# A change to a kernel

A Trainium2 kernel in Tile for eight cores. Each change is traced through the code before it is run; then its result is given, and at the end why.

## The inputs

From the reference program:

~~~python
D_MODEL = 1024
BATCH = 1
SEQ = 128
DEPTH = 2
DEC_BATCH = 1
DEC_SEQ = 512
PAST_LEN = 128
GRID_W = 64
POOL_WINDOWS = (2, 4, 8, 16)
POOL_WIDTH = D_MODEL // 4
POOL_GROUP = POOL_WIDTH // len(POOL_WINDOWS)
HEAD_DIM = 64
N_HEADS = (D_MODEL // 2) // HEAD_DIM
N_KV_HEADS = 2
GQA_GROUP = N_HEADS // N_KV_HEADS
ATTN_WIDTH = N_HEADS * HEAD_DIM
KV_WIDTH = N_KV_HEADS * HEAD_DIM
WINDOW = 128
BLOCK = 128
ROPE_THETA = 10000.0
HY_WIDTH = D_MODEL - POOL_WIDTH - ATTN_WIDTH
HY_ORDER = 2
HY_EMB_DIM = 33
HY_FILTER_HIDDEN = 64
HY_MOD_SHIFT = 0.05
D_FF = 2816
IN_WIDTH = POOL_WIDTH + ATTN_WIDTH + 2 * KV_WIDTH + (HY_ORDER + 1) * HY_WIDTH
N_MOD = 9
NORM_EPS = 1e-6
NEG_INF = -1e30
kernel_name = "hybrid_pool_swa_hyena_diffusion_step"
F32 = jnp.float32
~~~

## The kernel

This version passes the check below. Parts that the changes do not touch are left out, as marked.

~~~python
import math
import numpy as np
import ml_dtypes
import concourse.bass as bass
import concourse.tile as tile
from concourse import mybir
BF = mybir.dt.bfloat16
HF = mybir.dt.float16
F32 = mybir.dt.float32
I32 = mybir.dt.int32
ALU = mybir.AluOpType
ACT = mybir.ActivationFunctionType
AX = mybir.AxisListType
ALL = ("core_a", "core_b", "hbm")
# ... lines 15 to 21 stand in the diff
        "c_ctx": (ALL,),
        "ada_w": (None, ALL, None),
        "ffn_wg": (None, None, None, ALL),
# ... lines 25 to 40 stand in the diff
    T["ones"] = np.full((128, 128), 1.0 / 1024).astype(bf16)
    T["epsr"] = np.full((1, 256), 1.0).astype(bf16)
    q = np.arange(128)[:, None]
    kk = np.arange(128)[None, :]
    m = np.zeros((128, 2, 128), np.float32)
    m[:, 0] = np.where(kk >= q, 0.0, -1e30)
    m[:, 1] = np.where(kk <= q, 0.0, -1e30)
    T["mask"] = m.reshape(128, 256).astype(bf16)
    t = np.arange(512)
    inv = 10000.0 ** (-np.arange(16) / 16.0)
    cos = np.zeros((512, 64))
# ... lines 52 to 59 left out
    band = np.zeros((4, 128, 4, 144), np.float32)
    bandp = np.zeros((4, 128, 128), np.float32)
    for g, win in enumerate((2, 4, 8, 16)):
        for L in (512, 128):
            P = np.zeros((L, L))
            for o in range(L):
                lo, hi = max(o - win // 2, 0), min(o + win // 2, L)
# ... lines 67 to 77 left out
    for L, nm in ((512, "dft"), (128, "dftp")):
# ... lines 79 to 81 left out
        S = np.sin(ang)
        S[:, 0] = (-1.0) ** np.arange(L)
        full = np.stack([C, S, S.T]).reshape(3, L // 128, 128, L).transpose(2, 0, 1, 3).reshape(128, -1)
        T[nm] = full.astype(bf16)
    z = []
    tr = []
    for L in (512, 128):
        tt = np.linspace(0.0, 1.0, L, dtype=np.float32)[:, None].astype(np.float64)
        f = np.linspace(1e-4, 15.0, 16, dtype=np.float32)[None, :].astype(np.float64)
        w = 2.0 * math.pi * np.arange(L)[:, None] / L
        z.append(np.concatenate([tt, np.cos(f * w), -np.sin(f * w)], axis=1))
        tr.append(tt[:, 0])
    z = np.concatenate(z, axis=0).T.astype(np.float32)
    zhi = z.astype(bf16)
    zlo = (z - zhi.astype(np.float32)).astype(bf16)
    T["zt"] = np.concatenate([zhi, zlo], axis=0)
# ... lines 98 to 104 stand in the diff
    def __init__(self, name, cond, chunk, idx):
        self.name, self.cond, self.chunk, self.idx = name, cond, chunk, idx
        self.prio = 0
# ... lines 108 to 115 stand in the diff
    grp = nc.s_assert_within(pid >> 1, 0, 3, skip_runtime_bounds_check_because=because)
    kvh = nc.s_assert_within(pid >> 2, 0, 1, skip_runtime_bounds_check_because=because)
    from contextlib import ExitStack
    with ExitStack() as es:
        cst = es.enter_context(tc.sbuf_pool(name="cst", bufs=1))
        wk = es.enter_context(tc.sbuf_pool(name="wk", bufs=2))
        ps = es.enter_context(tc.psum_pool(name="ps", bufs=2))
        def mx(shape, dt=F32, name="mx"):
            return ps.tile(shape, dt, name=name, tag="mx", bufs=4)
        def load(shape, dt, name, src, eng=None, tag=None, bufs=1, pool=None, **kw):
            t_ = (pool or cst).tile(shape, dt, name=name, tag=tag or name, bufs=bufs)
            (eng or SY).dma_start(out=t_[:] if "o" not in kw else kw["o"](t_), in_=src)
            return t_
        flip = [0]
        def evac(out, in_, scale=None, bias=None):
            flip[0] ^= 1
            if flip[0]:
                if scale is None and bias is None:
                    S.copy(out, in_)
                else:
                    S.activation(out, in_, ACT.Identity, scale=1.0 if scale is None else scale, bias=0.0 if bias is None else bias)
            else:
                if scale is None and bias is None:
                    V.tensor_copy(out, in_)
                elif bias is None:
# ... lines 141 to 157 stand in the diff
                inc = cc.remote_dma_broadcast_einops(out, in_, remote_sem=recv, rearrange=rearrange, repeat=repeat)
                cc.wait_inc(recv, inc, acquire=[out])
# ... lines 160 to 176 stand in the diff
        V.memset(st2[:], 0.0)
        SY.dma_start(out=st1[0:72, :], in_=ins["ada_b"][0].rearrange("(r f) -> r f", f=128))
        SY.dma_start(out=st1[72:120, :], in_=ins["norm_w"].rearrange("l i (r f) -> (l i r) f", f=128))
        wts = {}
        def load_ffn(l, i):
            g_ = cst.tile([128, 8, 352], BF, name=f"wg{l}{i}", tag="wg", bufs=2)
# ... lines 183 to 220 stand in the diff
                SY.dma_start(out=st2[r0 + 1:r0 + 2, 64 * h:64 * h + 64].rearrange("o (d c) -> o d c", d=2), in_=ins["hy_decay"][l:l + 1, :, bass.ds(pid * 32, 32)])
            SY.dma_start(out=st2[r0 + 2:r0 + 3, 0:64].rearrange("o (d c) -> o d c", d=2), in_=ins["hy_bias"][l:l + 1, :, bass.ds(pid * 32, 32)])
# ... lines 223 to 239 stand in the diff
        for h in range(2):
            SY.dma_start(out=fw1[33 * h:33 * h + 33], in_=ins["hy_f_w1"].rearrange("l a b -> a l b"))
# ... lines 242 to 274 stand in the diff
        V.tensor_copy(col1[:], pt[:, 0:120])
        modv = {}
        SSt, SHt, GGt = {}, {}, {}
        def mod_stage(l, j0, j1, nm, bias_col):
# ... lines 279 to 281 left out
            for j in range(n * 8):
                PE.matmul(mp[:, 2 * j:2 * j + 2], ada[l][:, (j0 * 8 + j) * 128:(j0 * 8 + j + 1) * 128], scb[:], start=True, stop=True)
# ... lines 284 to 295 left out
            for j in range(j0, j1):
                i, kind = divmod(j, 3)
                src = mm[:, j - j0]
                if kind == 0:
                    SHt[l, i] = src
                elif kind == 1:
                    t_ = cst.tile([128, 8, 2], F32, name=f"ss{l}{i}")
                    V.scalar_tensor_tensor(t_[:], src, 1.0, col1[:, 72 + (l * 3 + i) * 8:72 + (l * 3 + i) * 8 + 8].unsqueeze(2).to_broadcast([128, 8, 2]), ALU.add, ALU.mult)
                    SSt[l, i] = t_
                else:
                    if i != 1:
                        t_ = cst.tile([128, 8, 2], F32, name=f"gg{l}{i}")
# ... lines 308 to 312 left out
        class Emitter:
# ... lines 314 to 321 left out
            def rel(self, n=1):
                self.live -= n
            def set(self, name, delay=0.0):
                self.ev[name] = self.t + delay
            def run(self):
                while self.tasks:
# ... lines 328 to 356 left out
                    if "unlock" in o:
                        del self.held[o["unlock"]]
                    if "prio" in o:
                        k[0] = o["prio"]
                    for e in o.get("set", ()):
                        self.ev[e] = k[2]
        em = Emitter()
# ... lines 364 to 370 stand in the diff
                    S.activation(junk[:], s.xt[:], ACT.Square, accum_out=ss[:, a:a + 1])
                else:
# ... lines 373 to 380 stand in the diff
            yield 0, 1.2 + 0.4 * k, {"set": [("xn", s.name) for s in group]}
        def start_stream(s):
            yield 0, 0, {"need": [("xn", s.name)] + ([] if s.idx < 1 else [("mod", 0, 0)]), "mx": 0 if s.idx < 1 else 2}
            xn = s.xn
            h = wk.tile([128, 8, 128], HF, name="h" + s.name, bufs=1)
            pp = [ps.tile([128, 4, 128], BF, name="xtp", tag="dn" if s.idx < 1 else "mx", bufs=2 if s.idx < 1 else 4) for _ in range(2)]
            for d in range(8):
                PE.transpose(pp[d // 4][:, d % 4, :], xn[:, 128 * d:128 * d + 128], ident[:])
            yield 0.6, 0.1, {"need": [("mod", 0, 0)]}
# ... lines 390 to 395 left out
            if s.idx >= 1:
                em.rel(2)
            yield 0, 1.0
        def send(s, snd, banks, g):
            for e in range(4):
                S.activation(snd[:, :, e, :], banks[0][:, e, :].rearrange("p (r j) -> p r j", r=8), ACT.Identity, scale=g[:, e, s.cond:s.cond + 1], bias=0.0)
            V.tensor_tensor(snd[:, :, 4:8, :].rearrange("p r d j -> p d r j"), banks[1][:].rearrange("p d (r j) -> p d r j", r=8),
                            g[:, 4:8, s.cond:s.cond + 1].unsqueeze(3).to_broadcast([128, 4, 8, 16]), ALU.mult)
# ... lines 404 to 410 stand in the diff
                for f in range(3):
                    m = 128 if f < 2 else 96
                    for k in range(8):
                        PE.matmul(acc[0:m, f, :], w_[:, k, 128 * f:128 * f + m], s.h(k), start=(k == 0), stop=(k == 7))
# ... lines 415 to 426 stand in the diff
                    m = 128 if f < 2 else 96
                    for e in range(4):
                        d = 4 * b + e
                        PE.matmul(banks[b][:, e, :], wd_[0:m, f, 128 * d:128 * d + 128], hm[0:m, f, :], start=(f == 0 and e == 0), stop=(f == 2), skip_group_check=True)
# ... lines 431 to 434 left out
        def exchange(s, l, i):
            base = s.prio
            yield 0, 0, {"need": ["own"]}
            rcv = wk.tile([128, 8, 128], BF, name="rcv" + s.name, bufs=1)
# ... lines 439 to 474 stand in the diff
            s.hr = hr
            yield 0, 1.2 + 4.0, {"prio": base}
        RNG = ((0, 512), (512, 128))
        MAGIC = 12582912.0
        cols = cst.tile([128, 96], F32, name="cols")
        sinkf = cst.tile([128, 2], F32, name="sinkf")
        sink8 = cst.tile([128, 2], F32, name="sink8")
        kcT = cst.tile([64, 2, 128], BF, name="kcT")
        coef = {}
        ropew = {}
        def col(l, r, p0=0, p1=128):
            return cols[p0:p1, 72 + NR * l + r:72 + NR * l + r + 1]
        def prep0():
            yield 0, 0, {"mx": 1}
# ... lines 489 to 499 stand in the diff
            for t_ in range(2):
                V.tensor_tensor(cn[:, :, t_, :], rope[:, 0:256].rearrange("p (a d) -> p a d", a=4), w_[:, t_, :].unsqueeze(1).to_broadcast([128, 4, 64]), ALU.mult)
                for h in range(2):
                    for x_ in range(2):
                        o = 32 * h + 16 * x_
# ... lines 505 to 512 stand in the diff
            V.tensor_copy(kcT[:, l, :], pk[0:64, 0:128])
            pp_ = mx([128, 64], BF, name="ppw")
            PE.transpose(pp_[0:64, 0:32], pw[:, l, :], ident[0:32, 0:32])
            pwT = wk.tile([64, 32], BF, name="pwT")
            V.tensor_scalar(pwT[:], pp_[0:64, 0:32], col(l, 11, 0, 64), None, ALU.mult)
            em.rel(2)
# ... lines 519 to 526 stand in the diff
            nd = wk.tile([128, 1], F32, name="nd")
            V.scalar_tensor_tensor(nd[:], col(l, 1), -1.0, col(l, 1), ALU.mult, ALU.min)
            dk = wk.tile([128, 640], F32, name="dk", bufs=1)
            S.activation(dk[:], trow[:], ACT.Exp, scale=nd[:])
# ... lines 531 to 533 left out
            V.tensor_scalar(fr[:], cols[0:64, 72 + NR * l + 5:72 + NR * l + 7], 1.0 / (2 * math.pi), None, ALU.mult)
            V.tensor_tensor(fb[:], fr[:], cols[0:64, 72 + NR * l + 3:72 + NR * l + 5], ALU.mult)
            def sine(p_, q, w, out):
                t_ = wk.tile([64, 512], F32, name="fa", bufs=1)
                V.tensor_scalar(t_[:, 0:w], p_, fr[:, q:q + 1], fb[:, q:q + 1], ALU.mult, ALU.add)
                r_ = wk.tile([64, 512], F32, name="fr_", bufs=1)
# ... lines 540 to 585 left out
            pT = mx([128, 5, 128], BF, name="pkT")
# ... lines 587 to 598 left out
            for q, (nt, tb, base) in enumerate(((4, dft, 0), (1, dftp, 4))):
# ... lines 600 to 602 left out
                pn = mx([128, 4, 64], name="pn")
# ... lines 604 to 627 left out
        def mixer_in(s, l):
            wq, wb = wts["in", l]
            c = s.chunk
            st = s.state(l)
# ... lines 632 to 638 left out
            em.set(("up", l, s.cond, c), 0.9)
            em.rel()
            yield 0.5, 0.3, {"mx": 1}
            pq = mx([128, 3, 64], name="pq")
            for k in range(8):
                PE.matmul(pq[:].rearrange("p t d -> p (t d)"), hc[:, k, :], wq[:, k, :], start=(k == 0), stop=(k == 7))
            em.set(("win", s.name, l))
            yield 0.7, 0.1
            ss = wk.tile([128, 2], F32, name="qss")
# ... lines 648 to 653 stand in the diff
                V.tensor_tensor(rs[:], pq[:, 0:2, :], qkn[:, l, :].rearrange("p (t d) -> p t d", t=2), ALU.mult)
            else:
# ... lines 656 to 659 left out
                for x_ in range(2):
                    qv = pq[:, 0:2, :].rearrange("p t (h x e) -> p (t h) x e", h=2, x=2)[:, :, 1 - x_, :]
                    sv = sn[:, c].rearrange("p t (h x e) -> p (t h) x e", h=2, x=2)[:, :, x_, :]
# ... lines 663 to 671 stand in the diff
                V.tensor_copy(st["kv"][:, 0:64], qb[:, 1, :])
                V.tensor_copy(st["kv"][:, 64:128], st["v"][:, 0, :])
                kvr = wk.tile([128, 8, 128], BF, name="kvr", bufs=1)
                coll(kvr[:], st["kv"][:], "kv", repeat="R p f -> S p R f")
                for h in range(2):
# ... lines 677 to 683 stand in the diff
            yield 0.15, 0
            evac(st["qT"][:, c, :], pT[0:64, 0, :])
            evac(st["kT"][:, c, :], pT[0:64, 1, :])
            em.rel()
            em.set(("qk", l, s.cond, c), 0.5)
        def attn_block(l, st, cond, j, nblk):
            ctx = cond == 1
            lo, hi = max(0, j - 1), min(nblk, j + 2)
            nl = (hi - lo) * 128
# ... lines 693 to 709 left out
            S.activation(pr[:, 0:W], sp[:, 0:W], ACT.Exp, bias=nb[:], scale=0.125, accum_out=sm[:])
            es_ = wk.tile([128, 1], F32, name="aes")
            S.activation(es_[:], sinkf[:, l:l + 1], ACT.Exp, bias=nb[:])
            em.rel()
            yield 0, 1.8
# ... lines 715 to 721 stand in the diff
            pT = mx([128, 4, 128], BF, name="ppT")
            for a in range(nb_):
                PE.transpose(pT[:, a, :], pn[:, 128 * a:128 * a + 128], ident[:])
            yield 0.08 * nb_, 0
            pTs = wk.tile([128, 4, 128], BF, name="pTs")
            evac(pTs[:, 0:nb_, :], pT[:, 0:nb_, :])
            em.rel()
            yield 0, 0.6, {"mx": 1}
# ... lines 730 to 770 stand in the diff
                for h in range(2):
                    for w in range(nt):
                        for a in range(nt):
                            PE.matmul(zp[:, nt * h + w, :], tb[:, h, a, 128 * w:128 * w + 128], z[:, a, :], start=(a == 0), stop=(a == nt - 1))
# ... lines 775 to 779 left out
                Y = wk.tile([128, 2 * nt, 32], BF, name=f"yf{nt}", tag="yf")
                V.tensor_tensor(Y[:, 0:nt, :], o1[:, 0:nt, :], o2[:, nt:2 * nt, :], ALU.subtract)
                V.tensor_tensor(Y[:, nt:, :], o2[:, 0:nt, :], o1[:, nt:2 * nt, :], ALU.add)
                em.rel()
                if o == 0:
# ... lines 785 to 797 stand in the diff
                    yield 0, 0, {"mx": 1}
                    yp = mx([128, nt, 32], name="yp")
                    for a in range(nt):
                        for j in range(2 * nt):
                            tab = tb[:, 0 if j < nt else 2, j % nt, 128 * a:128 * a + 128]
# ... lines 803 to 809 stand in the diff
                else:
                    for a in range(nt):
# ... lines 812 to 820 stand in the diff
            st = s.state(l)
            c = s.chunk
            yield 0, 0, {"need": [("hy", l, s.cond, c), ("att", l, s.cond, c), ("prep", l), ("mod", l, 1)], "prio": s.prio - 30}
            banks = [ps.tile([128, 4, 128], F32, name="dn", bufs=2) for _ in range(2)]
            for d in range(8):
                PE.matmul(banks[d // 4][:, d % 4, :], wo[l][:, 128 * d:128 * d + 128], st["YT"][:, 128 * c:128 * c + 128], start=True, stop=True)
# ... lines 827 to 830 left out
        def state(cond, l):
            if (cond, l) not in states:
                nt, nm = (4, "S") if cond else (1, "P")
                st = {
# ... lines 835 to 837 left out
                    "up": wk.tile([128, 128 * nt + 2], BF, name="up" + nm, bufs=1),
                    "uc": wk.tile([128, 128 * nt], BF, name="uc" + nm, bufs=1),
                    "YT": wk.tile([128, 128 * nt], BF, name="YT" + nm, bufs=1),
                }
                if not cond:
                    st["kv"] = wk.tile([128, 128], BF, name="kv" + nm, bufs=1)
# ... lines 844 to 847 left out
        def final(s):
# ... lines 849 to 851 left out
            pf = mx([128, 8, 128], BF, name="pfin")
# ... lines 853 to 877 left out
        def loads():
# ... lines 879 to 885 left out
            yield 0, 0, {"need": [("win", n, 0) for n in everyone]}
            load_win(1)
            em.set(("w", 1, 1))
            yield 0, 0, {"need": [("ffn", n, 0, 2) for n in everyone]}
            load_ffn(1, 1)
            em.set(("w", 1, 2))
        def mods():
            yield from mod_stage(0, 0, 3, "a", col1[:, 0:24])
# ... lines 894 to 900 stand in the diff
        for s in streams:
            s.xt = xs[s.idx]
            s.state = lambda l, cond=s.cond: state(cond, l)
        def own_columns():
            yield 0, 0, {"mx": 1}
            po = mx([128, 8, 80], BF, name="po")
            for d in range(8):
                PE.transpose(po[:, d, :], xo[:, 128 * d:128 * d + 128], ident[0:80, 0:80])
# ... lines 909 to 919 left out
        em.add(prep0(), 5, need=["small"])
# ... lines 921 to 925 left out
        for l in range(2):
            em.add(filters(l), 40 if l == 0 else 3000, need=["prep0"] if l == 0 else [("coef", 0)])
            em.add(prep(l), 45 if l == 0 else 3001, need=["prep0"] if l == 0 else [("qk", 0, 1, 3)])
            for cond, nt in ((1, 4), (0, 1)):
                base = 100 * (3 * l + 1) + (1000 if cond == 0 else 0)
                em.add((lambda l=l, cond=cond, nt=nt: (yield from hyena(l, state(cond, l), cond, nt)))(), base - 45, need=[("up", l, cond, 0)])
                for j in range(nt):
                    em.add((lambda l=l, cond=cond, nt=nt, j=j: (yield from attn_block(l, state(cond, l), cond, j, nt)))(), base - 42 + j,
                           need=[("qk", l, cond, a) for a in range(max(0, j - 1), min(nt, j + 2))] + ["prep0", ("prep", l)])
        with tc.manual_schedule(engines=MANUAL):
            em.run()
~~~

## The check

Each version is built for the chip and then run in the instruction-level simulator with its race detector on. The run must end, and the outputs must be finite and agree with the reference within bounds. A version can fail by a data race, a semaphore race, a deadlock, NaN or inf, wrong values, a read of memory that it has not written, or a refusal by the build. The simulator fills memory that was never written with NaN and refuses most reads of bytes that still belong to an earlier tile. Tile gives a tile its slot at its first write; tiles of one tag take their slots in the order in which the code first writes them, while other ready work may be reordered; a deadlock over slots is found when the kernel is built.

## Change 1, to the kernel above

~~~diff
--- before.py
+++ after.py
@@ -15,7 +15,6 @@
 GROUPS = [list(range(8))]
 bf16 = ml_dtypes.bfloat16
 EPS = 1e-6
-RMAGIC = float(0x5F3759DF)
 def input_shard_spec():
     return {
         "c": (None, ALL),
@@ -25,16 +24,6 @@
         "ffn_wu": (None, None, None, ALL),
         "ffn_wd": (None, None, ALL, None),
     }
-def _rsqrt_poly():
-    v = np.exp(np.linspace(0, np.log(4.0), 20001)).astype(np.float32)
-    i = v.view(np.int32).astype(np.float64)
-    y0 = np.rint(i * -0.5 + RMAGIC).astype(np.int32).view(np.float32).astype(np.float64)
-    e = v * y0 * y0
-    lo, hi = e.min(), e.max()
-    k = 400
-    x = 0.5 * (lo + hi) + 0.5 * (hi - lo) * np.cos(np.pi * (np.arange(k) + 0.5) / k)
-    c2, c1, c0 = np.polyfit(x, x ** -0.5, 2, w=x ** 0.5)
-    return float(c0), float(c1), float(c2)
 def _tables():
     T = {}
     T["ident"] = np.eye(128).astype(bf16)
@@ -98,7 +87,6 @@
     T["trow"] = np.concatenate(tr)[None, :].astype(np.float32)
     p = np.arange(128)
     T["pair"] = ((p[:, None] % 64) == (p[None, :] % 64)).astype(np.float32)
-    T["one32"] = np.ones((1, 32)).astype(bf16)
     return T
 MANUAL = {mybir.EngineType.PE, mybir.EngineType.DVE, mybir.EngineType.Activation, mybir.EngineType.Pool}
 class Stream:
@@ -108,8 +96,6 @@
 def kernel(tc, ins, outs):
     nc = tc.nc
     V, S, PE, SY, GP = nc.vector, nc.scalar, nc.tensor, nc.sync, nc.gpsimd
-    c0, c1, c2 = _rsqrt_poly()
-    sc2 = math.sqrt(c2)
     T = {k: nc.inline_tensor(v, name="tab_" + k) for k, v in _tables().items()}
     pid = SY.partition_id()
     because = "partition id is 0..7"
@@ -141,17 +127,18 @@
                     V.tensor_scalar(out, in_, scale, None, ALU.mult)
                 else:
                     V.tensor_scalar(out, in_, scale, bias, ALU.mult, ALU.add)
-        def rsqrt(v_ap, p, n, nm, premul=1.0):
-            y = wk.tile([128, n], F32, name="rs_y" + nm)
-            a = wk.tile([128, n], F32, name="rs_a" + nm)
-            e = wk.tile([128, n], F32, name="rs_e" + nm)
-            r = wk.tile([128, n], F32, name="rs_r" + nm)
-            V.tensor_scalar(y[:p].bitcast(I32), v_ap.bitcast(I32), -0.5, RMAGIC, ALU.mult, ALU.add)
-            V.scalar_tensor_tensor(a[:p], y[:p], sc2, v_ap, ALU.mult, ALU.mult)
-            V.tensor_tensor(e[:p], a[:p], y[:p], ALU.mult)
-            V.scalar_tensor_tensor(a[:p], e[:p], c1 / sc2, e[:p], ALU.add, ALU.mult)
-            V.scalar_tensor_tensor(r[:p], a[:p], c0, y[:p], ALU.add, ALU.mult)
+        epsc = cst.tile([128, 1], F32, name="epsc")
+        V.memset(epsc[:], EPS)
+        def rsqrt(v_ap, shape, nm, scale):
+            t = wk.tile(shape, F32, name="rt" + nm)
+            S.activation(t[:], v_ap, ACT.Ln, scale=scale, bias=epsc[:])
+            r = wk.tile(shape, F32, name="rs" + nm)
+            S.activation(r[:], t[:], ACT.Exp, scale=-0.5)
             return r
+        def sigmoid(out, in_, tmp, sign_in=-1.0):
+            S.activation(tmp, in_, ACT.Exp, scale=sign_in)
+            S.activation(tmp, tmp, ACT.Ln, scale=1.0, bias=1.0)
+            S.activation(out, tmp, ACT.Exp, scale=-1.0)
         def coll(out, in_, stream, rearrange=None, repeat=None):
             with tc.collective(replica_groups=GROUPS, shared_outs=[out], sems=1, stream=stream) as cc:
                 (recv,) = cc.sems
@@ -160,17 +147,15 @@
         cb = cst.tile([128, 2], BF, name="cb")
         S.dma_start(out=cb[:, 0:1], in_=ins["c_ctx"].rearrange("(p o) -> p o", o=1))
         S.dma_start(out=cb[:, 1:2], in_=ins["c"].rearrange("o p -> p o"))
+        ada = [cst.tile([128, 9216], BF, name="ada0", tag="ada")]
+        def load_ada(l, q0, q1, step):
+            for q in range(q0, q1, step):
+                SY.dma_start(out=ada[l][:, 1024 * q:1024 * (q + step)], in_=ins["ada_w"][l, :, 1024 * q:1024 * (q + step)])
+        load_ada(0, 0, 3, 1)
         ident = load([128, 128], BF, "ident", T["ident"][:, :])
         identh = cst.tile([128, 128], HF, name="identh")
         V.tensor_copy(identh[:], ident[:])
-        ada = [cst.tile([128, 9216], BF, name="ada0", tag="ada")]
-        def load_ada(l, q0, q1):
-            for q in range(q0, q1):
-                SY.dma_start(out=ada[l][:, 1024 * q:1024 * q + 1024], in_=ins["ada_w"][l, :, 1024 * q:1024 * q + 1024])
-        load_ada(0, 0, 3)
-        xs = []
-        for j in (0, 1):
-            xs.append(load([128, 1024], BF, f"xs{j}", ins["x_sample"][0, 128 * j:128 * j + 128, :], pool=wk, tag=f"rcvS{j}"))
+        xs = [load([128, 1024], BF, "xs0", ins["x_sample"][0, 0:128, :], pool=wk, tag="rcvS0")]
         st1 = cst.tile([128, 128], BF, name="st1")
         st2 = cst.tile([128, 128], BF, name="st2")
         V.memset(st1[:], 0.0)
@@ -183,38 +168,25 @@
             u_ = cst.tile([128, 8, 352], BF, name=f"wu{l}{i}", tag="wu", bufs=2)
             d_ = cst.tile([128, 3, 1024], BF, name=f"wd{l}{i}", tag="wd", bufs=2)
             for t_, nm in ((g_, "ffn_wg"), (u_, "ffn_wu")):
-                for k in range(0, 8, 2):
-                    SY.dma_start(out=t_[:, k:k + 2, :], in_=ins[nm][l, i].rearrange("(k p) f -> p k f", p=128)[:, k:k + 2, :])
+                for k in range(0, 8, 4):
+                    SY.dma_start(out=t_[:, k:k + 4, :], in_=ins[nm][l, i].rearrange("(k p) f -> p k f", p=128)[:, k:k + 4, :])
             for f in range(3):
                 m = 128 if f < 2 else 96
-                for h in range(2):
-                    SY.dma_start(out=d_[0:m, f, 512 * h:512 * h + 512], in_=ins["ffn_wd"][l, i, 128 * f:128 * f + m, 512 * h:512 * h + 512])
+                SY.dma_start(out=d_[0:m, f, :], in_=ins["ffn_wd"][l, i, 128 * f:128 * f + m, :])
             wts["f", l, i] = (g_, u_, d_)
-        for j in (2, 3):
+        load_ffn(0, 0)
+        for j in range(1, 4):
             xs.append(load([128, 1024], BF, f"xs{j}", ins["x_sample"][0, 128 * j:128 * j + 128, :], pool=wk, tag=f"rcvS{j}"))
         xs.append(load([128, 1024], BF, "xp", ins["x_prompt"][0], pool=wk, tag="rcvP"))
-        load_ffn(0, 0)
+        load_ada(0, 3, 9, 2)
         xo = wk.tile([80, 1024], BF, name="xo", tag="kvr", bufs=1)
-        for j in range(4):
-            SY.dma_start(out=xo[16 * j:16 * j + 16, :], in_=ins["x_sample"][0, bass.ds(pid * 16 + 128 * j, 16), :])
+        for c in range(4):
+            SY.dma_start(out=xo[16 * c:16 * c + 16, :], in_=ins["x_sample"][0, bass.ds(pid * 16 + 128 * c, 16), :])
         SY.dma_start(out=xo[64:80, :], in_=ins["x_prompt"][0, bass.ds(pid * 16, 16), :])
-        load_ada(0, 3, 9)
         ones = load([128, 128], BF, "ones", T["ones"][:, :])
-        def load_win(l):
-            wq = cst.tile([128, 8, 192], BF, name=f"wq{l}", tag="wq")
-            wb = cst.tile([128, 8, 128], BF, name=f"wb{l}", tag="wb")
-            wi = ins["w_in"][l].rearrange("(k p) f -> p k f", p=128)
-            SY.dma_start(out=wb[:, :, 0:32], in_=wi[:, :, bass.ds(pid * 32, 32)])
-            SY.dma_start(out=wb[:, :, 32:64], in_=wi[:, :, bass.ds(pid * 32 + 1536, 32)])
-            SY.dma_start(out=wb[:, :, 64:96], in_=wi[:, :, bass.ds(pid * 32 + 1024, 32)])
-            SY.dma_start(out=wb[:, :, 96:128], in_=wi[:, :, bass.ds(pid * 32 + 1280, 32)])
-            SY.dma_start(out=wq[:, :, 0:64], in_=wi[:, :, bass.ds(pid * 64 + 256, 64)])
-            SY.dma_start(out=wq[:, :, 64:128], in_=wi[:, :, bass.ds(kvh * 64 + 768, 64)])
-            SY.dma_start(out=wq[:, :, 128:192], in_=wi[:, :, bass.ds(kvh * 64 + 896, 64)])
-            wts["in", l] = (wq, wb)
-        load_win(0)
+        brow = cst.tile([1, 2, 128], BF, name="brow")
         NR = 12
-        for l in range(2):
+        def small(l):
             r0 = 72 + NR * l
             SY.dma_start(out=st2[r0:r0 + 1, :].rearrange("o (d c) -> o d c", d=4), in_=ins["hy_f_b3"][l:l + 1, :].rearrange("l (d c) -> l d c", d=4)[:, :, bass.ds(pid * 32, 32)])
             for h in range(2):
@@ -223,17 +195,32 @@
             SY.dma_start(out=st2[r0 + 3:r0 + 4, 0:64], in_=ins["hy_f_b1"][l:l + 1, :])
             SY.dma_start(out=st2[r0 + 4:r0 + 5, 0:64], in_=ins["hy_f_b2"][l:l + 1, :])
             SY.dma_start(out=st2[r0 + 5:r0 + 7, 0:64], in_=ins["hy_sin_freq"][l])
-            for dst, src in ((32, 512), (64, 0), (96, 256)):
-                SY.dma_start(out=st2[r0 + 7:r0 + 10, dst:dst + 32], in_=ins["hy_short_w"][l, :, bass.ds(pid * 32 + src, 32)])
-                SY.dma_start(out=st2[r0 + 10:r0 + 11, dst:dst + 32], in_=ins["hy_short_b"][l:l + 1, bass.ds(pid * 32 + src, 32)])
-            SY.dma_start(out=st2[r0 + 8:r0 + 9, 0:32], in_=T["one32"][:, :])
+            SY.dma_start(out=st2[r0 + 7:r0 + 10, 32:128].rearrange("o (g c) -> o g c", g=3), in_=ins["hy_short_w"][l].rearrange("o (g c) -> o g c", g=3)[:, :, bass.ds(pid * 32, 32)])
+            SY.dma_start(out=st2[r0 + 10:r0 + 11, 32:128].rearrange("o (g c) -> o g c", g=3), in_=ins["hy_short_b"][l:l + 1, :].rearrange("o (g c) -> o g c", g=3)[:, :, bass.ds(pid * 32, 32)])
             SY.dma_start(out=st2[r0 + 11:r0 + 12, 0:64], in_=ins["pool_scale"][l:l + 1, bass.ds(grp * 64, 64)])
-        SY.dma_start(out=st2[0:72, :], in_=ins["ada_b"][1].rearrange("(r f) -> r f", f=128))
-        mask = load([128, 256], BF, "mask", T["mask"][:, :])
-        rope = load([128, 512], F32, "rope", T["rope"][:, :])
-        zt = load([66, 640], BF, "zt", T["zt"][:, :])
-        trow = load([128, 640], F32, "trow", T["trow"][0:1, :].partition_broadcast(128).rearrange("p o f -> p (o f)"))
-        pair = load([128, 128], F32, "pair", T["pair"][:, :])
+            SY.dma_start(out=brow[:, l, :], in_=st2[r0 + 10:r0 + 11, :])
+        def load_win(l):
+            wq = cst.tile([128, 8, 192], BF, name=f"wq{l}", tag="wq")
+            wb = cst.tile([128, 8, 128], BF, name=f"wb{l}", tag="wb")
+            wi = ins["w_in"][l].rearrange("(k p) f -> p k f", p=128)
+            SY.dma_start(out=wb[:, :, 0:32], in_=wi[:, :, bass.ds(pid * 32, 32)])
+            for g in range(3):
+                SY.dma_start(out=wb[:, :, 32 + 32 * g:64 + 32 * g], in_=wi[:, :, bass.ds(pid * 32 + 1024 + 256 * g, 32)])
+            SY.dma_start(out=wq[:, :, 0:64], in_=wi[:, :, bass.ds(pid * 64 + 256, 64)])
+            for g in range(2):
+                SY.dma_start(out=wq[:, :, 64 + 64 * g:128 + 64 * g], in_=wi[:, :, bass.ds(kvh * 64 + 768 + 128 * g, 64)])
+            wts["in", l] = (wq, wb)
+        wo = []
+        wpls = []
+        def load_wout(l):
+            w_ = cst.tile([128, 1024], BF, name=f"wo{l}")
+            wpl = cst.tile([64, 1024], BF, name=f"wpl{l}", tag="wpl")
+            SY.dma_start(out=wpl[:], in_=ins["w_out"][l, bass.ds(grp * 64, 64), :])
+            SY.dma_start(out=w_[96:128, :], in_=ins["w_out"][l, bass.ds(pid * 32 + 768, 32), :])
+            SY.dma_start(out=w_[0:64, :], in_=ins["w_out"][l, bass.ds(pid * 64 + 256, 64), :])
+            wpls.append(wpl)
+            wo.append(w_)
+        small(0)
         fw1 = cst.tile([66, 2, 64], BF, name="fw1")
         fw2 = cst.tile([128, 2, 64], BF, name="fw2")
         fw3 = cst.tile([64, 2, 128], BF, name="fw3")
@@ -242,33 +229,36 @@
             SY.dma_start(out=fw2[64 * h:64 * h + 64], in_=ins["hy_f_w2"].rearrange("l a b -> a l b"))
         for l in range(2):
             SY.dma_start(out=fw3[:, l].rearrange("h (d c) -> h d c", d=4), in_=ins["hy_f_w3"][l].rearrange("h (d c) -> h d c", d=4)[:, :, bass.ds(pid * 32, 32)])
+        zt = load([66, 640], BF, "zt", T["zt"][:, :])
+        trow = load([128, 640], F32, "trow", T["trow"][0:1, :].partition_broadcast(128).rearrange("p o f -> p (o f)"))
+        pair = load([128, 128], F32, "pair", T["pair"][:, :])
+        pw = cst.tile([32, 2, 64], BF, name="pw")
+        SY.dma_start(out=pw[:], in_=ins["pool_w"].rearrange("l g c d -> (g c) l d")[bass.ds(pid * 32, 32), :, :])
+        rope = load([128, 512], F32, "rope", T["rope"][:, :])
+        qkn = cst.tile([128, 2, 128], BF, name="qkn")
+        for k, nm in enumerate(("q_norm", "k_norm")):
+            SY.dma_start(out=qkn[:, :, 64 * k:64 * k + 64], in_=ins[nm][:, :].partition_broadcast(128))
+        kcr = cst.tile([128, 2, 64], BF, name="kcr")
+        vcr = cst.tile([128, 2, 64], BF, name="vcr")
+        for t_, nm in ((kcr, "cache_k"), (vcr, "cache_v")):
+            SY.dma_start(out=t_[:], in_=ins[nm][0].rearrange("l t k d -> t l (k d)")[:, :, bass.ds(kvh * 64, 64)])
+        sinkb = cst.tile([128, 2], BF, name="sinkb")
+        for l in range(2):
+            SY.dma_start(out=sinkb[:, l:l + 1], in_=ins["attn_sink"][l:l + 1, bass.ds(pid, 1)].partition_broadcast(128).rearrange("p o f -> p (o f)"))
+        load_wout(0)
+        load_win(0)
+        mask = load([128, 256], BF, "mask", T["mask"][:, :])
         dft = load([128, 3, 4, 512], BF, "dft", T["dft"][:, :].rearrange("p (a b c) -> p a b c", a=3, b=4))
         dftp = load([128, 3, 1, 128], BF, "dftp", T["dftp"][:, :].rearrange("p (a b c) -> p a b c", a=3, b=1))
         band = load([128, 704], BF, "band", T["band"][bass.ds(grp, 1), :, :].rearrange("o p f -> p (o f)"))
-        qkn = cst.tile([128, 2, 128], BF, name="qkn")
-        sinkb = cst.tile([128, 2], BF, name="sinkb")
-        kcr = cst.tile([128, 2, 64], BF, name="kcr")
-        vcr = cst.tile([128, 2, 64], BF, name="vcr")
-        wo = []
-        pw = cst.tile([32, 2, 64], BF, name="pw")
-        for l in range(2):
-            SY.dma_start(out=qkn[:, l, 0:64], in_=ins["q_norm"][l:l + 1, :].partition_broadcast(128).rearrange("p o f -> p (o f)"))
-            SY.dma_start(out=qkn[:, l, 64:128], in_=ins["k_norm"][l:l + 1, :].partition_broadcast(128).rearrange("p o f -> p (o f)"))
-            SY.dma_start(out=sinkb[:, l:l + 1], in_=ins["attn_sink"][l:l + 1, bass.ds(pid, 1)].partition_broadcast(128).rearrange("p o f -> p (o f)"))
-            SY.dma_start(out=kcr[:, l, :], in_=ins["cache_k"][0, l].rearrange("t k d -> t (k d)")[:, bass.ds(kvh * 64, 64)])
-            SY.dma_start(out=vcr[:, l, :], in_=ins["cache_v"][0, l].rearrange("t k d -> t (k d)")[:, bass.ds(kvh * 64, 64)])
-            w_ = cst.tile([128, 1024], BF, name=f"wo{l}")
-            SY.dma_start(out=w_[32:64, :], in_=ins["w_out"][l, bass.ds(pid * 32 + 768, 32), :])
-            SY.dma_start(out=w_[64:128, :], in_=ins["w_out"][l, bass.ds(pid * 64 + 256, 64), :])
-            SY.dma_start(out=pw[:, l, :], in_=ins["pool_w"][l].rearrange("g c d -> (g c) d")[bass.ds(pid * 32, 32), :])
-            wo.append(w_)
+        SY.dma_start(out=st2[0:72, :], in_=ins["ada_b"][1].rearrange("(r f) -> r f", f=128))
+        small(1)
         load_ffn(0, 1)
-        epsb = cst.tile([1, 128], BF, name="epsb")
-        epsr = cst.tile([1, 16], BF, name="epsr")
-        V.memset(epsb[:], 1.0)
-        V.memset(epsr[:], EPS)
         scb = cst.tile([128, 2], BF, name="scb")
-        S.activation(scb[:], cb[:], ACT.Silu)
+        sct = cst.tile([128, 2], F32, name="sct")
+        scs = cst.tile([128, 2], F32, name="scs")
+        sigmoid(scs[:], cb[:], sct[:])
+        V.tensor_tensor(scb[:], scs[:], cb[:], ALU.mult)
         col1 = cst.tile([128, 120], F32, name="col1")
         pt = mx([128, 128], BF, name="ptr")
         PE.transpose(pt[:, 0:120], st1[0:120, :], ident[0:120, 0:120])
@@ -364,7 +354,6 @@
         def start_norm(group):
             k = len(group)
             ss = wk.tile([128, k], F32, name=f"ss{k}", bufs=1)
-            v = wk.tile([128, k], F32, name=f"v{k}", bufs=1)
             for a, s in enumerate(group):
                 if s.idx % 2 == 0:
                     junk = wk.tile([128, 1024], BF, name="junk", tag="t1")
@@ -373,8 +362,7 @@
                     junk = wk.tile([128, 1024], BF, name="junk2", tag="hc", bufs=1)
                     V.scalar_tensor_tensor(junk[:], s.xt[:], 1.0, s.xt[:], ALU.mult, ALU.mult, accum_out=ss[:, a:a + 1])
             yield 0, 1.2 * ((k + 1) // 2)
-            V.tensor_scalar(v[:], ss[:], 1.0 / 1024, EPS, ALU.mult, ALU.add)
-            r = rsqrt(v[:], 128, k, f"s{k}")
+            r = rsqrt(ss[:], [128, k], f"s{k}", 1.0 / 1024)
             for a, s in enumerate(group):
                 s.xn = wk.tile([128, 1024], BF, name="xn", tag="snd" + s.name, bufs=1)
                 V.tensor_scalar(s.xn[:], s.xt[:], r[:, a:a + 1], None, ALU.mult)
@@ -404,7 +392,9 @@
         def ffn(s, l, i):
             wg_, wu_, wd_ = wts["f", l, i // 2]
             hm = wk.tile([128, 3, 128], BF, name="hm")
-            sg = wk.tile([128, 3, 128], BF, name="sg")
+            sg = wk.tile([128, 3, 128], F32, name="sg")
+            gs = wk.tile([128, 3, 128], F32, name="gs", bufs=1)
+            parts = ((128, slice(0, 2)), (96, slice(2, 3)))
             for b, w_ in enumerate((wg_, wu_)):
                 yield 0, 0, {"lock": "gu"[b]}
                 acc = ps.tile([128, 3, 128], F32, name="gu"[b], bufs=1)
@@ -415,12 +405,18 @@
                     if f < 2:
                         yield 0.45, 0, {"lock": "gu"[b]}
                 if b == 0:
-                    S.activation(sg[:, 0:2, :], acc[:, 0:2, :], ACT.Silu)
-                    S.activation(sg[0:96, 2, :], acc[0:96, 2, :], ACT.Silu)
+                    for m, f in parts:
+                        S.activation(sg[0:m, f, :], acc[0:m, f, :], ACT.Exp, scale=-1.0)
+                    for m, f in parts:
+                        S.activation(sg[0:m, f, :], sg[0:m, f, :], ACT.Ln, scale=1.0, bias=1.0)
+                    for m, f in parts:
+                        S.activation(sg[0:m, f, :], sg[0:m, f, :], ACT.Exp, scale=-1.0)
+                    for m, f in parts:
+                        V.tensor_tensor(gs[0:m, f, :], sg[0:m, f, :], acc[0:m, f, :], ALU.mult)
                 else:
-                    V.tensor_tensor(hm[:, 0:2, :], sg[:, 0:2, :], acc[:, 0:2, :], ALU.mult)
-                    V.tensor_tensor(hm[0:96, 2, :], sg[0:96, 2, :], acc[0:96, 2, :], ALU.mult)
-                yield 0.45, 0.05 if b == 0 else 0.75, {"unlock": "gu"[b], "prio": s.prio - (3, 7)[b], "need": [] if b == 0 else [("mod", l, i)]}
+                    for m, f in parts:
+                        V.tensor_tensor(hm[0:m, f, :], gs[0:m, f, :], acc[0:m, f, :], ALU.mult)
+                yield 0.45, 0.05 if b == 0 else 1.1, {"unlock": "gu"[b], "prio": s.prio - (3, 7)[b], "need": [] if b == 0 else [("mod", l, i)]}
             banks = [ps.tile([128, 4, 128], F32, name="dn", bufs=2) for _ in range(2)]
             for b in range(2):
                 for f in range(3):
@@ -439,36 +435,44 @@
             coll(rcv[:], s.snd[:].rearrange("p s d j -> p s (d j)"), "x" + s.name, rearrange="R p S f -> S p R f")
             l2, i2 = (l, i + 1) if i < 2 else (l + 1, 0)
             yield 0, 0.9 + 4.0, {"prio": base - 50}
-            t1 = wk.tile([128, 4, 128], BF, name="t1")
-            V.tensor_tensor(t1[:], rcv[:, 0:4, :], rcv[:, 4:8, :], ALU.add)
-            t2 = wk.tile([128, 2, 128], BF, name="t2")
-            V.tensor_tensor(t2[:], t1[:, 0:2, :], t1[:, 2:4, :], ALU.add)
-            t3 = wk.tile([128, 128], F32, name="t3")
-            V.tensor_tensor(t3[:], t2[:, 0, :], t2[:, 1, :], ALU.add)
             xn = wk.tile([128, 8, 16], F32, name="x" + s.name)
-            V.tensor_tensor(xn[:].rearrange("p d j -> p (d j)"), s.x[:].rearrange("p d j -> p (d j)"), t3[:], ALU.add)
+            xf_ = s.x[:].rearrange("p d j -> p (d j)")
+            if i == 1 or s.idx == 3:
+                yield 0, 0, {"mx": 1}
+                tot = mx([128, 128], name="tot")
+                for r_ in range(8):
+                    PE.matmul(tot[:], ident[:], rcv[:, r_, :], start=(r_ == 0), stop=(r_ == 7))
+                yield 0.45, 0
+                V.tensor_tensor(xn[:].rearrange("p d j -> p (d j)"), xf_, tot[:], ALU.add)
+                em.rel()
+            else:
+                t1 = wk.tile([128, 4, 128], BF, name="t1")
+                V.tensor_tensor(t1[:], rcv[:, 0:4, :], rcv[:, 4:8, :], ALU.add)
+                t2 = wk.tile([128, 2, 128], BF, name="t2")
+                V.tensor_tensor(t2[:], t1[:, 0:2, :], t1[:, 2:4, :], ALU.add)
+                t3 = wk.tile([128, 128], F32, name="t3")
+                V.tensor_tensor(t3[:], t2[:, 0, :], t2[:, 1, :], ALU.add)
+                V.tensor_tensor(xn[:].rearrange("p d j -> p (d j)"), xf_, t3[:], ALU.add)
             s.x = xn
             if l2 == 2:
                 yield 0, 1.6
                 return
             sq = wk.tile([128, 8, 16], BF, name="sq")
             S.activation(sq[:], xn[:], ACT.Square)
-            yield 0, 2.0, {"need": [("mod", l2, i2)], "mx": 1}
+            yield 0, 0.8 if i == 1 or s.idx == 3 else 1.9, {"need": [("mod", l2, i2)], "mx": 1}
             vps = mx([128, 16], name="vps")
-            PE.matmul(vps[:], epsb[:], epsr[:, 0:16], start=True, stop=False)
             for d in range(8):
-                PE.matmul(vps[:], ones[:], sq[:, d, :], start=False, stop=(d == 7))
+                PE.matmul(vps[:], ones[:], sq[:, d, :], start=(d == 0), stop=(d == 7))
             xm = wk.tile([128, 8, 16], F32, name="xm")
             cd = s.cond
             V.tensor_tensor(xm[:], xn[:], SSt[l2, i2][:, :, cd:cd + 1].to_broadcast([128, 8, 16]), ALU.mult)
-            yield 0.25, 0.1
-            r = rsqrt(vps[:], 128, 16, "x")
+            r = rsqrt(vps[:], [128, 16], "x", 1.0)
+            yield 0.25, 0.3
             em.rel()
             xr = wk.tile([128, 8, 16], F32, name="xr")
             V.tensor_tensor(xr[:], xm[:], r[:].unsqueeze(1).to_broadcast([128, 8, 16]), ALU.mult)
             ho = wk.tile([128, 8, 16], HF, name="ho" + s.name, bufs=1)
             V.tensor_tensor(ho[:], xr[:], SHt[l2, i2][:, :, cd:cd + 1].to_broadcast([128, 8, 16]), ALU.add)
-            yield 0, 0.6
             hr = wk.tile([128, 8, 8, 16], HF, name="h" + s.name, bufs=1)
             coll(hr[:].rearrange("p r d j -> p r (d j)"), ho[:].rearrange("p d j -> p (d j)"), "x" + s.name, repeat="R p f -> S p R f")
             s.h = lambda d: hr[:, :, d, :]
@@ -489,11 +493,20 @@
             pt2 = mx([128, 128], BF, name="ptr2")
             PE.transpose(pt2[:, 0:96], st2[0:96, :], ident[0:96, 0:96])
             V.tensor_copy(cols[:], pt2[:, 0:96])
+            for l in range(2):
+                V.memset(col(l, 8, 0, 32), 1.0)
             V.tensor_copy(sinkf[:], sinkb[:])
             V.tensor_scalar(sink8[:], sinkf[:], 8.0, None, ALU.mult)
             em.rel()
             yield 0.2, 1.0, {"set": ["prep0"]}
+        diag = {}
+        one1 = cst.tile([1, 128], BF, name="one1")
+        V.memset(one1[:], 1.0)
         def prep(l):
+            dg = wk.tile([128, 3, 128], BF, name="dg", bufs=1)
+            for k in range(3):
+                V.tensor_scalar(dg[:, k, :], ident[:], col(l, 7 + k), None, ALU.mult)
+            diag[l] = dg
             cn = wk.tile([128, 4, 2, 64], F32, name="cn", bufs=1)
             sn = wk.tile([128, 4, 2, 64], F32, name="sn", bufs=1)
             w_ = qkn[:, l, :].rearrange("p (t d) -> p t d", t=2)
@@ -505,8 +518,9 @@
                         o2 = 32 * h + 16 * (1 - x_)
                         V.tensor_tensor(sn[:, :, t_, o:o + 16], rope[:, 256:512].rearrange("p (a d) -> p a d", a=4)[:, :, o:o + 16], w_[:, t_, o2:o2 + 16].unsqueeze(1).to_broadcast([128, 4, 16]), ALU.mult)
             ropew[l] = (cn, sn)
-            wpl = cst.tile([64, 1024], BF, name=f"wpl{l}", tag="wpl")
-            SY.dma_start(out=wpl[:], in_=ins["w_out"][l, bass.ds(grp * 64, 64), :])
+            if l == 1:
+                load_wout(1)
+            wpl = wpls[l]
             yield 0, 0, {"mx": 2}
             pk = mx([128, 256], BF, name="pk")
             PE.transpose(pk[0:64, 0:128], kcr[:, l, :], ident[:])
@@ -519,8 +533,8 @@
             yield 0.2, 2.5, {"mx": 2}
             for h in range(2):
                 pf = mx([128, 512], name="pf")
-                PE.matmul(pf[0:32, :], pwT[:], wpl[:, 512 * h:512 * h + 512], start=True, stop=True)
-                evac(wo[l][0:32, 512 * h:512 * h + 512], pf[0:32, :])
+                PE.matmul(pf[64:96, :], pwT[:], wpl[:, 512 * h:512 * h + 512], start=True, stop=True)
+                evac(wo[l][64:96, 512 * h:512 * h + 512], pf[64:96, :])
             em.rel(2)
             yield 0.6, 0.6, {"set": [("prep", l)]}
         def filters(l):
@@ -648,6 +662,7 @@
             for t_ in range(2):
                 jk = wk.tile([128, 64], F32, name="qjk")
                 S.activation(jk[:], pq[:, t_, :], ACT.Square, accum_out=ss[:, t_:t_ + 1])
+            r = rsqrt(ss[:], [128, 2], "q", 1.0 / 64)
             S.copy(st["v"][:, c, :], pq[:, 2, :])
             rs = wk.tile([128, 2, 64], F32, name="rsn")
             if s.cond == 0:
@@ -663,9 +678,6 @@
                     ov = r2[:].rearrange("p t (h x e) -> p (t h) x e", h=2, x=2)[:, :, x_, :]
                     V.tensor_tensor(ov, qv, sv, ALU.mult)
                 V.tensor_tensor(rs[:], rc[:], r2[:], ALU.add)
-            vv = wk.tile([128, 2], F32, name="qvv")
-            V.tensor_scalar(vv[:], ss[:], 1.0 / 64, EPS, ALU.mult, ALU.add)
-            r = rsqrt(vv[:], 128, 2, "q")
             qb = wk.tile([128, 2, 64], HF, name="qb")
             V.tensor_tensor(qb[:], rs[:], r[:].unsqueeze(2).to_broadcast([128, 2, 64]), ALU.mult)
             if s.cond == 0:
@@ -677,7 +689,7 @@
                     SY.dma_start(out=outs[2][0, l, :, h, :], in_=kvr[:, 4 * h, 0:64])
                     SY.dma_start(out=outs[3][0, l, :, h, :], in_=kvr[:, 4 * h, 64:128])
             em.rel()
-            yield 0, 2.8, {"mx": 1}
+            yield 0, 1.7, {"mx": 1}
             pT = mx([128, 2, 128], HF, name="pqT")
             for t_ in range(2):
                 PE.transpose(pT[0:64, t_, :], qb[:, t_, :], identh[:])
@@ -715,7 +727,7 @@
             dn = wk.tile([128, 1], F32, name="adn")
             V.tensor_tensor(dn[:], sm[:], es_[:], ALU.add)
             V.reciprocal(dn[:], dn[:])
-            pn = wk.tile([128, 512], BF, name="pn_")
+            pn = wk.tile([128, 512], BF, name="pn_", bufs=1)
             V.tensor_scalar(pn[:, 0:W], pr[:, 0:W], dn[:], None, ALU.mult)
             yield 0, 0.9, {"mx": 1}
             nb_ = W // 128
@@ -730,41 +742,33 @@
             op = mx([128, 128], name="op")
             for a in range(nb_):
                 vv = st["v"][:, lo + a, :] if a < hi - lo else vcr[:, l, :]
-                PE.matmul(op[64:128, :], vv, pTs[:, a, :], start=(a == 0), stop=(a == nb_ - 1))
+                PE.matmul(op[0:64, :], vv, pTs[:, a, :], start=(a == 0), stop=(a == nb_ - 1))
             yield 0.06 * nb_, 0
-            evac(st["YT"][64:128, 128 * j:128 * j + 128], op[64:128, :])
+            evac(st["YT"][0:64, 128 * j:128 * j + 128], op[0:64, :])
             em.rel()
             em.set(("att", l, cond, j), 0.5)
-        def conv_step(l, st, cond, nt, c):
-            lo = max(0, 128 * c - 1)
-            hi = 128 * c + 127 if c < nt - 1 else 128 * nt
-            up, uc = st["up"], st["uc"]
-            ua = wk.tile([128, 130], F32, name="ua")
-            w = hi - lo
-            V.tensor_scalar(ua[:, 0:w], up[:, 1 + lo:1 + hi], col(l, 8), col(l, 10), ALU.mult, ALU.add)
-            V.scalar_tensor_tensor(ua[:, 0:w], up[:, lo:hi], col(l, 7), ua[:, 0:w], ALU.mult, ALU.add)
-            V.scalar_tensor_tensor(uc[:, lo:hi], up[:, 2 + lo:2 + hi], col(l, 9), ua[:, 0:w], ALU.mult, ALU.add)
         def hyena(l, st, cond, nt):
             q = 0 if nt == 4 else 1
             L = 128 * nt
             tb = dft if q == 0 else dftp
-            uc = st["uc"]
+            uc, up = st["uc"], st["up"]
             ut = wk.tile([128, nt, 128], BF, name=f"ut{nt}", bufs=1)
-            for c in range(nt + 1):
-                if c < nt:
-                    yield 0, 0, {"need": [("up", l, cond, c)]}
-                    conv_step(l, st, cond, nt, c)
-                    yield 0, 1.3
-                if c > 0:
-                    yield 0, 0, {"mx": 1}
-                    pT = mx([128, 128], BF, name="puT")
-                    PE.transpose(pT[:], uc[:, 128 * c - 128:128 * c], ident[:])
-                    S.copy(ut[:, c - 1, :], pT[:])
-                    em.rel()
-                    yield 0.08, 0.4
+            dg = diag[l]
+            for c in range(nt):
+                yield 0, 0, {"need": [("up", l, cond, min(c + 1, nt - 1)), ("prep", l)], "mx": 1}
+                pu = mx([128, 2, 128], name="pu")
+                for k in range(3):
+                    PE.matmul(pu[:, 0, :], up[:, 128 * c + k:128 * c + k + 128], dg[:, k, :], start=(k == 0), stop=False)
+                PE.matmul(pu[:, 0, :], one1[:], brow[:, l, :], start=False, stop=True)
+                for k in range(3):
+                    PE.matmul(pu[96:128, 1, :], dg[:, k, 96:128], up[:, 128 * c + k:128 * c + k + 128], start=(k == 0), stop=(k == 2))
+                S.copy(ut[:, c, :], pu[:, 0, :])
+                S.activation(uc[96:128, 128 * c:128 * c + 128], pu[96:128, 1, :], ACT.Identity, scale=1.0, bias=col(l, 10, 96, 128))
+                em.rel()
+                yield 0.45, 0.6
             yield 0, 0, {"need": [("coef", l)]}
             k1, k2 = coef[l, q]
-            z = ut[:, :, 64:96]
+            z = ut[:, :, 32:64]
             for o in range(2):
                 yield 0, 0, {"mx": 1}
                 zp = mx([128, 2 * nt, 32], name="zp")
@@ -785,13 +789,13 @@
                     yield 0, 0, {"mx": 1}
                     dp = mx([128, 512], name="dp")
                     if nt == 1:
-                        PE.matmul(dp[0:32, 0:128], ut[:, 0, 0:32], band[:, 576:704], start=True, stop=True)
+                        PE.matmul(dp[64:96, 0:128], ut[:, 0, 0:32], band[:, 576:704], start=True, stop=True)
                     else:
                         for a in range(4):
                             o_lo, o_hi = max(0, 128 * a - 8), min(512, 128 * a + 136)
                             b0 = 144 * a + o_lo - (128 * a - 8)
-                            PE.matmul(dp[0:32, o_lo:o_hi], ut[:, a, 0:32], band[:, b0:b0 + o_hi - o_lo], start=(a == 0), stop=(a == 3), skip_group_check=True)
-                    S.copy(st["YT"][0:32, :], dp[0:32, 0:L])
+                            PE.matmul(dp[64:96, o_lo:o_hi], ut[:, a, 0:32], band[:, b0:b0 + o_hi - o_lo], start=(a == 0), stop=(a == 3), skip_group_check=True)
+                    S.copy(st["YT"][64:96, :], dp[64:96, 0:L])
                     em.rel()
                 yield 0.07 * nt if o == 0 else 0, 0.3 + 0.25 * nt
                 if o == 0:
@@ -803,7 +807,7 @@
                             PE.matmul(yp[:, a, :], tab, Y[:, j, :], start=(j == 0), stop=(j == 2 * nt - 1))
                     yield 0.054 * nt * nt, 0.05
                     z1 = wk.tile([128, nt, 32], BF, name=f"z1{nt}")
-                    V.tensor_tensor(z1[:], yp[:], ut[:, :, 96:128], ALU.mult)
+                    V.tensor_tensor(z1[:], yp[:], ut[:, :, 64:96], ALU.mult)
                     z = z1
                     em.rel()
                     yield 0, 0.4
@@ -812,9 +816,9 @@
                         yield 0, 0, {"mx": 1}
                         yp = mx([128, 128], name="yp2")
                         for j in range(2 * nt):
-                            PE.matmul(yp[32:64, :], Y[:, j, :], tb[:, 0 if j < nt else 2, j % nt, 128 * a:128 * a + 128], start=(j == 0), stop=(j == 2 * nt - 1))
+                            PE.matmul(yp[96:128, :], Y[:, j, :], tb[:, 0 if j < nt else 2, j % nt, 128 * a:128 * a + 128], start=(j == 0), stop=(j == 2 * nt - 1))
                         yield 0.12 * nt, 0
-                        V.tensor_tensor(st["YT"][32:64, 128 * a:128 * a + 128], yp[32:64, :], uc[32:64, 128 * a:128 * a + 128], ALU.mult)
+                        V.tensor_tensor(st["YT"][96:128, 128 * a:128 * a + 128], yp[96:128, :], uc[96:128, 128 * a:128 * a + 128], ALU.mult)
                         em.rel()
                         em.set(("hy", l, cond, a), 0.5)
         def out_proj(s, l):
@@ -894,7 +898,7 @@
             yield 0, 0, {"need": ["late"]}
             yield from mod_stage(0, 3, 9, "b", col1[:, 24:72])
             ada.append(cst.tile([128, 9216], BF, name="ada1", tag="ada"))
-            load_ada(1, 0, 9)
+            load_ada(1, 0, 9, 3)
             yield 0, 15, {"prio": 2000, "need": [("ffn", "P", 0, 0), "prep0"]}
             yield from mod_stage(1, 0, 9, "c", cols[:, 0:72])
         streams = [Stream(f"S{c}", 1, c, c) for c in range(4)] + [Stream("P", 0, 0, 4)]
~~~

### Trace

1. The diff in order.
   - `RMAGIC`, `_rsqrt_poly` and table `one32` are removed; `rsqrt` becomes Ln then Exp on ScalarE with bias `epsc`; `sigmoid` is new.
   - Loads are reordered and merged: `load_ada` gains a step, `small(l)` becomes a function, and `brow` [1,2,128] is new.
   - `load_wout` fills `wo` and `wpl`; `epsb` and `epsr` go; `scb` comes from `sigmoid`.
   - `ffn`: `sg` becomes F32 and `gs` is new with bufs=1.
   - `exchange`: a PE sum into `tot` (tag mx) on some paths.
   - `prep0` sets row 8 of `cols`; `prep` builds `dg` (bufs=1); the pool product moves to rows 64:96.
   - `mixer_in` calls `rsqrt` earlier; `pn_` drops to bufs=1; attention output moves to rows 0:64.
   - `conv_step` is replaced by matmuls into `pu`; the hyena output moves to rows 96:128.

2. Norms. The old form multiplied `ss` by 1/1024 and added EPS. The new `S.activation(t[:], v_ap, ACT.Ln, scale=scale, bias=epsc[:])` gives ln(ss/1024+1e-6), and Exp with -0.5 gives the inverse root. In `exchange`, `ones` holds 1/1024, so scale 1.0 is right, and EPS now comes from the bias instead of the removed K=1 matmul. The accumulation now starts at `start=(d == 0)`, d=0, and stops at d=7, so the bits are cleared by the first matmul. `epsc` is written by `V.memset` before any use. In `mixer_in`, `r` uses 1/64. All three scales match.

3. Sigmoid. exp(-ln(1+exp(-x))) equals 1/(1+exp(-x)). In `ffn`, `parts` is (128, f 0:2) and (96, f 2:3), so the unwritten rows 96:128 of f=2 are never read. Each `gs` multiply has one PSUM input, `acc`; the `hm` multiply likewise has one. The Trainium skill (PSUM page) allows a VectorE instruction only one PSUM tensor input; that holds here.

4. Loads. `load_ada(0,0,3,1)` covers columns 0..3071; `load_ada(0,3,9,2)` has q=3,5,7 and covers 3072..9215; `load_ada(1,0,9,3)` has q=0,3,6. FFN k=0,4 take four slices each. `xs` order stays S0..S3, P. `st2` rows 72..95 come from `small(0)` and `small(1)`, and rows 0..71 from `ada_b[1]`. `brow[:, l, :]` copies row r0+10, whose columns 0:32 hold the zeros of `V.memset(st2[:], 0.0)`. Every byte that is read has a writer.

5. Channel order. `wb` slot g at 32+32g now loads 1024+256g, so 32:64 is group 0, 64:96 group 1, 96:128 group 2. `hy_short_w` uses the same g order. The old code had group 0 at 64:96, group 1 at 96:128 and group 2 at 32:64. New reads are `z = ut[:, :, 32:64]`, then `ut[:, :, 64:96]`, then `uc[96:128]`: groups 0, 1, 2 as before. `wo` rows are attention 0:64, pool 64:96, hyena 96:128, and `YT` is written to the same rows. Consistent.

6. Convolution. For c=0, `up[:, k:k+128]` with k=0,1,2 gives t-1, t, t+1, because `up` has one pad column in front. The old code used `up[1+lo]` with row 8, `up[lo]` with row 7, `up[2+lo]` with row 9; the same taps. c=3 ends at column 384+2+128=514, the width. The need `min(c + 1, nt - 1)` covers the right neighbour at c=0 and c=2. Rows 0:32 get centre weight 1 by `V.memset(col(l, 8, 0, 32), 1.0)` in place of `one32`, with weights 7 and 9 zero from the memset.

7. `pu` is [128,2,128] F32, 1024 bytes, one bank. The first group opens at k=0 and closes with the `one1` matmul (K=1). Only then does the second open in quadrant 3 with `start`. The Trainium skill (PSUM page) says such a start clears bits and not data, so column block 0 survives. ScalarE adds the bias to `uc` from `col(l, 10, 96, 128)`, and `ut` has its bias from `brow`. Outputs at 64:96 and 96:128 with M=32 sit on legal column positions.

8. `tot` adds eight `rcv` slices, start at r_=0 and stop at r_=7, through `ident`. It takes one mx and releases it before the next `"mx": 1` or the early return. The count balances.

9. `wpl` keeps one slot. `load_wout(1)` runs in `prep(1)`, where layer 1's write stood before, and `wo[1]` is read by `out_proj` only after `("prep", l)`. `dg = diag[l]` is read before the first `need` of `hyena`; for layer 1 that relies on `prep(1)` having begun before `("up", 1, cond, 0)`. `mixer_in` also uses the rope tables of `prep`, but the line that gates it is left out.

10. Does `dg` with bufs=1 form a cycle? Layer 1's write waits for every `hyena(0)` matmul that reads `dg`, the prompt's included. `prep(1)` needs only `("qk", 0, 1, 3)`, but its priority is 3001 against 1055 and 55. A cycle would form if it were emitted while the prompt's `up` still waited on later VectorE work. The emitter's choice is left out.

11. Does `gs` with bufs=1 form a cycle? If a second stream wrote `gs` before the first emitted `hm`, VectorE would wait on itself. After unlocking g, the first stream drops to `s.prio - 3` and is ready after 0.05, and its u steps yield 0.45 with no delay. Within one phase it therefore finishes first, if it is also the stream with the lower `s.prio`. A prompt stream overtaken by a sample stream stays possible, and the printed lines do not show it happening.

12. `pn_` with bufs=1: block j+1's write waits for block j's transposes on PE. That is ordinary back pressure unless an intervening PE instruction needs a later VectorE result. Nothing printed forces one.

13. Weighing: arithmetic, layouts, writers and operands all close. What remains is the slot order of `gs`, `dg` and `pn_`, which would show as a deadlock when built. The riskiest new access is the `gs` write, closed within a phase by `"prio": s.prio - (3, 7)[b]` for streams that go in order of `s.prio`. The forecast is a pass, with deadlock as the main alternative.

Verdict before the run: it passes the check (chance of passing: 58 in 100).

### Result

The version deadlocked.

~~~text
concourse.bass_interp.DeadlockException: Deadlock detected!
Tile wg11_3090 (needed by I-3093, InstDMACopy from kernel.py::172) is waiting for a slot of tag 'wg' of pool 'cst' (bufs=2); all of that tag's slots are held by wg01_230, wg10_1184.
Tile wu11_3091 (needed by I-3095, InstDMACopy from kernel.py::172) is waiting for a slot of tag 'wu' of pool 'cst' (bufs=2); all of that tag's slots are held by wu01_231, wu10_1185.
Tile wb1_1842 (needed by I-1843, InstDMACopy from kernel.py::206) is waiting for a slot of tag 'wb' of pool 'cst' (bufs=1); all of that tag's slots are held by wb0_202.
Tile wd11_3092 (needed by I-3097, InstDMACopy from kernel.py::175) is waiting for a slot of tag 'wd' of pool 'cst' (bufs=2); all of that tag's slots are held by wd01_232, wd10_1186.
Tile dg_1666 (needed by I-1667, InstTensorScalarPtr from kernel.py::508) is waiting for a slot of tag 'dg' (without tag= or offset=, a tile's tag is its name) of pool 'wk' (bufs=1); all of that tag's slots are held by dg_1025.
If the tiles on a line above must be live at the same time, raise bufs= for their tag or give some of them another tag.
Core 0, ins I-1668, InstTensorScalarPtr from kernel.py::508 deadlocked waiting for instruction I-1667, InstTensorScalarPtr from kernel.py::508 to start in instruction I-1668
Core 0, ins I-1669, InstTensorScalarPtr from kernel.py::508 deadlocked waiting for instruction I-1668, InstTensorScalarPtr from kernel.py::508 to start in instruction I-1669
Core 0, ins I-1672, InstTensorTensor from kernel.py::514 deadlocked waiting for instruction I-1669, InstTensorScalarPtr from kernel.py::508 to start in instruction I-1672
Core 0, ins I-1673, InstTensorTensor from kernel.py::519 deadlocked waiting for instruction I-1672, InstTensorTensor from kernel.py::514 to start in instruction I-1673
Core 0, ins I-1674, InstTensorTensor from kernel.py::519 deadlocked waiting for instruction I-1673, InstTensorTensor from kernel.py::519 to start in instruction I-1674
[cut]
~~~

## Trying a fix

Step 10 names it: dg_1666, written by I-1667 on line 508, needs the one slot that dg_1025 holds, and I-1668 queues behind it. A second slot is needed. Steps 11 and 12 name the same slip for gs and pn_, mended too; the message is cut.

~~~diff
--- before.py
+++ after.py
@@ -393,6 +393,6 @@
             wg_, wu_, wd_ = wts["f", l, i // 2]
             hm = wk.tile([128, 3, 128], BF, name="hm")
-            sg = wk.tile([128, 3, 128], F32, name="sg")
-            gs = wk.tile([128, 3, 128], F32, name="gs", bufs=1)
+            sg = wk.tile([128, 3, 128], F32, name="sg", bufs=1)
+            gs = wk.tile([128, 3, 128], BF, name="gs", bufs=2)
             parts = ((128, slice(0, 2)), (96, slice(2, 3)))
             for b, w_ in enumerate((wg_, wu_)):
@@ -504,5 +504,5 @@
         V.memset(one1[:], 1.0)
         def prep(l):
-            dg = wk.tile([128, 3, 128], BF, name="dg", bufs=1)
+            dg = wk.tile([128, 3, 128], BF, name="dg", bufs=2)
             for k in range(3):
                 V.tensor_scalar(dg[:, k, :], ident[:], col(l, 7 + k), None, ALU.mult)
@@ -724,5 +724,5 @@
             S.activation(es_[:], sinkf[:, l:l + 1], ACT.Exp, bias=nb[:])
             em.rel()
-            yield 0, 1.8
+            yield 0, 1.8, {"lock": "pn"}
             dn = wk.tile([128, 1], F32, name="adn")
             V.tensor_tensor(dn[:], sm[:], es_[:], ALU.add)
@@ -730,10 +730,10 @@
             pn = wk.tile([128, 512], BF, name="pn_", bufs=1)
             V.tensor_scalar(pn[:, 0:W], pr[:, 0:W], dn[:], None, ALU.mult)
-            yield 0, 0.9, {"mx": 1}
+            yield 0, 0.9, {"mx": 1, "lock": "pn"}
             nb_ = W // 128
             pT = mx([128, 4, 128], BF, name="ppT")
             for a in range(nb_):
                 PE.transpose(pT[:, a, :], pn[:, 128 * a:128 * a + 128], ident[:])
-            yield 0.08 * nb_, 0
+            yield 0.08 * nb_, 0, {"unlock": "pn"}
             pTs = wk.tile([128, 4, 128], BF, name="pTs")
             evac(pTs[:, 0:nb_, :], pT[:, 0:nb_, :])
@@ -754,7 +754,7 @@
             uc, up = st["uc"], st["up"]
             ut = wk.tile([128, nt, 128], BF, name=f"ut{nt}", bufs=1)
-            dg = diag[l]
             for c in range(nt):
                 yield 0, 0, {"need": [("up", l, cond, min(c + 1, nt - 1)), ("prep", l)], "mx": 1}
+                dg = diag[l]
                 pu = mx([128, 2, 128], name="pu")
                 for k in range(3):
~~~

Two dg slots serve both layers. Two bfloat16 gs slots restore the earlier sg margin; sg is written and read within one emitted step, so one slot suffices. Together the three tags take 4608 bytes per partition against 5376. The lock emits a block's pn_ write only after the previous block's transposes. The left-out emitter's treatment of a new lock name, and another hidden slot cycle, remain the risks; a pass is likelier than not. Chance of passing: 72 in 100.

The patched version passed the check.

The run confirms that the patched version as a whole passes; it was not run on a chip. The second `dg` slot cures the fault, but no run tested the other hunks alone. "A second slot is needed" is too strong: a `need=` that holds the rewrite back until the old readers are emitted is another possible cure, not run here. The patch also moves `dg = diag[l]` behind the need for `("prep", l)`, which ends the reliance that step 9 noted. "Steps 11 and 12 name the same slip" is too strong: both steps left theirs open, and the printed message names neither tile. The new lock guesses at the left-out emitter. It adds order between attention blocks that no run showed to be needed. `gs` gives up its F32 form.

## Why change 1 failed

The rule is stated under "The check": a tile takes its slot at its first write, and a deadlock over slots is found when the kernel is built. With `MANUAL` fixing VectorE's order, a one-slot rewrite on VectorE must not be emitted ahead of VectorE work that a reader of the old tile needs, directly or through another engine. The message shows layer 1's `dg` write waiting for layer 0's tile with VectorE queued behind it; that an unfinished `hyena` of layer 0 held the slot follows from the code, since nothing else printed reads `dg`. The kernel before the change had no `dg`: `conv_step` read `col(l, 7)` to `col(l, 10)` from `cols`, which holds both layers. Two slots serve two layers, so the second write never waits.

On a chip. The build stops while the instructions are being ordered, so no program exists and nothing reaches a chip.

The trace in hindsight. Step 10 named the right tile and the right kind of cycle, though the message does not say whether the prompt's or the sample's `hyena` held the slot. It then set the cycle aside: "The emitter's choice is left out." It leaned on priority 3001 against 1055 and 55, although a priority, unlike `need=`, names no event to wait for, and the deadlock shows that it did not hold `prep(1)` back.

The gate `("qk", 0, 1, 3)` names the sample alone, and only its last chunk. `cn` and `sn` also have `bufs=1`, yet that gate served them before the change: `mixer_in` branches on `if s.cond == 0:` to `qkn`, so the prompt skips the rope tables. `hyena` reads `dg` for `cond` 0 as well, and the `qk` event is set by `mixer_in`, so the gate names no `hyena` reader of either condition. The exact emission order was not settled by the printed lines, but the missing order was visible.

Step 9 is right that the line gating `mixer_in`'s use of the rope tables is left out. What is printed, in `em.add(prep(l), ...)`, is the gate of the layer 1 rewrite.

Step 13 ranked `gs` as the riskiest access; the printed message does not name it. The patched version gives `gs` two slots and puts a lock around `pn_`, so its pass does not show whether one slot without a lock would have held for either.

To carry over. When a one-slot tile is rewritten in a manually ordered schedule, list every reader of the old tile. Check that none of them needs work that may be emitted behind the rewrite on its engine. If one may, hold the rewrite back with a `need` or give the tag another slot; a priority gap does not order it after readers that are not yet ready.
